# A change to a kernel

A Trainium2 kernel in raw Bass. Each change is traced through the code before it is run; then its result is given, and at the end why.

## The inputs

From the reference program:

~~~python
D_MODEL = 1024
BATCH = 1
SEQ = 512
DEPTH = 2
DEC_BATCH = 8
DEC_SEQ = 8
PAST_LEN = 256
PAGE_SIZE = 128
EPS = 1e-6
DN_HEADS = 4
DN_HEAD_DIM = 128
DN_WIDTH = DN_HEADS * DN_HEAD_DIM
CONV_WIDTH = 4
DN_CHUNK = 64
SWA_GROUPS = ((128, 1), (512, 4), (2048, 16))
N_SWA_GROUPS = len(SWA_GROUPS)
SWA_HEADS = 4
SWA_HEAD_DIM = 64
SWA_WIDTH = N_SWA_GROUPS * SWA_HEADS * SWA_HEAD_DIM
SWA_OUT = SWA_HEADS * SWA_HEAD_DIM
SWA_BLOCK = 128
ROPE_THETA = 10000.0
POOL_WINDOWS = (2, 4, 8, 16)
N_POOL_GROUPS = len(POOL_WINDOWS)
POOL_GROUP = 384
POOL_WIDTH = N_POOL_GROUPS * POOL_GROUP
POOL_BUF = max(POOL_WINDOWS) - 1
N_BRANCH = 3
IN_SIZES = (3 * DN_WIDTH, DN_WIDTH, DN_HEADS, DN_HEADS, 3 * SWA_WIDTH, POOL_WIDTH, N_BRANCH * D_MODEL)
IN_COLS = sum(IN_SIZES)
PEER_KEYS = 128
PEER_EXPERTS = PEER_KEYS * PEER_KEYS
PEER_HEADS = 8
PEER_TOPK = 16
PEER_DKEY = 256
PEER_BLOCK = 128
kernel_name = "hybrid_deltanet_dilated_pool_peer_step"
~~~

The reference program's inputs, by name, type and shape:

~~~text
x_prompt: float32 [1, 512, 1024]
x_sample: float32 [8, 8, 1024]
state_delta: float32 [2, 8, 4, 128, 128]
state_conv: float32 [2, 8, 3, 1536]
cache_win0: float32 [2, 8, 128, 2, 4, 64]
cache_win1: float32 [2, 8, 256, 2, 4, 64]
cache_win2: float32 [2, 8, 256, 2, 4, 64]
state_pool: float32 [2, 8, 15, 1536]
norm_mix: float32 [2, 1024]
w_in: float32 [2, 1024, 8968]
conv_w: float32 [2, 4, 1536]
a_log: float32 [2, 4]
dt_bias: float32 [2, 4]
dn_norm: float32 [2, 128]
w_pool: float32 [2, 4, 384, 384]
pool_scale: float32 [2, 1536]
w_branch: float32 [2, 2304, 1024]
w_out: float32 [2, 1024, 1024]
norm_ffn: float32 [2, 1024]
peer_query: float32 [2, 1024, 2048]
peer_subkeys: float32 [2, 2, 128, 128]
peer_up: float32 [2, 16384, 1024]
peer_down: float32 [2, 16384, 1024]
norm_final: float32 [1024]
~~~

## The kernel

This version passes the check below. Parts that the changes do not touch are left out, as marked.

~~~python
import itertools
import math
import numpy as np
from contextlib import ExitStack
import concourse.bass as bass
from concourse import mybir
F32 = mybir.dt.float32
U32 = mybir.dt.uint32
ALU = mybir.AluOpType
ACT = mybir.ActivationFunctionType
AX = mybir.AxisListType
D = 1024
DEPTH = 2
SEQ, NB, NT = 512, 8, 8
PAST = 256
EPS = 1e-6
H, HD = 4, 128
# ... lines 18 to 20 left out
SLOTS, SD = 4, 64
SW = len(GROUPS) * SLOTS * SD
# ... lines 23 to 30 left out
KEYS, PH, TOPK = 128, 8, 16
EXPERTS = KEYS * KEYS
NQ = PH * 2
P = 128
TILES = 5
KT = D // P
NS = NB * NT
TOK = SEQ + NS
HALF = TOK // 2
# ... lines 40 to 45 left out
def cols(n):
    return slice(n * P, n * P + ROWS[n])
# ... lines 48 to 57 left out
def constants():
# ... lines 59 to 74 left out
    seg = [(k >= q), (k <= q)]
    for _, dil in GROUPS[1:]:
# ... lines 77 to 79 left out
    t, quad = i[:, None] % NT, i[:, None] // 32
    seg = [np.arange(128)[None] >= t]
    for _, dil in GROUPS[1:]:
        seg.append((PAST + t - np.arange(PAST)[None]) % dil == 0)
    k = np.arange(32)[None]
    for _, dil in GROUPS:
# ... lines 86 to 93 left out
    put("count", np.tile(np.stack(cnt)[None], (P, 1, 1)))
# ... lines 95 to 113 left out
        self.pe_a = make("pe_a")
        self.pe_b = make("pe_b")
        self.pe_c = make("pe_c")
        self.pe_d = make("pe_d")
        self.pe_e = make("pe_e")
        self.act_a = make("act_a")
        self.act_b = make("act_b")
# ... lines 121 to 123 left out
        self.dve_a = make("dve_a")
        self.dve_b = make("dve_b")
        self.dve_c = make("dve_c")
# ... lines 127 to 188 left out
AT_MIX, AT_LATE, AT_WORK = 0, 8192, 16384
AT_OC = AT_WORK + 16384
class Room:
    def __init__(self, nc, at, end):
        self.nc, self.at, self.end = nc, at, end
    def __call__(self, name, shape, dt=F32):
        at = self.at
# ... lines 196 to 215 left out
def ident(g, rows=P):
    return table(g, "ident", rows)[:, 0:rows]
# ... lines 218 to 222 left out
    g.turn = 1 - g.turn
    g.s = g.sets[g.turn]
def clear_other_set(pool, g):
    for first, last in g.runs[1 - g.turn]:
        pool.sem_clear(range(first, last + 1))
def clear_single(pool, runs):
    for first, last in runs:
# ... lines 230 to 301 left out
        last = nc.tensor.matmul(part_b(g, u), weights(k), rhs(k)[:, HALF:TOK], start=k == 0, stop=k == nk - 1)
# ... lines 303 to 503 left out
def delta_chunks(nc, g, t, o, l, zT, cc, vecs, ab, heads, gb, sb, slab):
# ... lines 505 to 510 left out
    qT = lambda n, h: cc[:, h, cols(n)]
# ... lines 512 to 517 left out
    bank = lambda b, r, w: g.ps[0:r, b, 0:H * w].rearrange("p (h c) -> p h c", h=H)
    depth = [LEVELS, LEVELS, LEVELS, LEVELS, 3]
    steps = [[(n, k - 1 - n) for n in reversed(range(TILES)) if 0 <= k - 1 - n < depth[n]] for k in range(TILES + LEVELS)]
    units = [unit for step in steps for unit in step]
# ... lines 522 to 527 left out
    turn = lambda unit: units.index(unit) % 2 if units.index(unit) >= wide else 0
# ... lines 529 to 535 left out
    with nc.Block() as block:
        @block.tensor
        def _(pe):
# ... lines 539 to 568 left out
            def update(n, j):
# ... lines 570 to 588 left out
                if j > 0:
# ... lines 590 to 594 left out
                    last.then_inc(s.pe_b, 1)
# ... lines 596 to 619 left out
        def _(act):
            link = Link(act, s.link_act)
            act.wait_ge(s.dve_b, 1)
            link(nc.scalar.activation(ab[:, :, 0:4], ab[:, :, 0:4], ACT.Exp, scale=-1.0))
            link(nc.scalar.activation(heads[:, 0:4], heads[:, 0:4], ACT.Exp))
            nc.scalar.activation(gb[:, :, 4:8], ab[:, :, 4:8], ACT.Exp, scale=-1.0).then_inc(s.act_b, 1)
            nc.scalar.activation(ab[:, :, 0:4], ab[:, :, 0:4], ACT.Ln, bias=1.0).then_inc(s.act_b, 1)
            for u in range(2 * TILES):
                n, v = u // 2, u % 2
                act.wait_ge(s.pe_e, u + 1)
                nc.scalar.copy((vrow if v else krow)[0:ROWS[n], n, :], g.ps[0:ROWS[n], u % 2, :]).then_inc(s.act_e, 1)
            for k, step in enumerate(steps):
                if k < TILES:
# ... lines 633 to 636 left out
                    if n >= 2:
                        act.wait_ge(s.dve_c, n - 1)
                    nc.scalar.activation(egr[:, (n % 2) * 512:(n % 2) * 512 + H * r].rearrange("p (h c) -> p h c", h=H),
                                         bank(2, P, r), ACT.Exp).then_inc(s.act_c, 1)
                for n, j in step:
                    if j:
                        act.wait_ge(s.pe_a, mixed((n, j)))
                        if j > 1:
                            act.wait_ge(s.pe_b, mixed((n, j - 1)))
                        nc.scalar.copy(heads_of(mid, n), bank(mid_bank((n, j)), ROWS[n], ROWS[n])).then_inc(s.act_a, 1)
        @block.vector
        def _(dve):
# ... lines 649 to 654 left out
            nc.vector.tensor_tensor(a, a, cl[:, :, 0:4], ALU.max).then_inc(s.dve_b, 1)
            dve.wait_ge(s.act_b, 2)
# ... lines 657 to 670 left out
            def products(n):
                r = ROWS[n]
                dve.wait_ge(s.act_d, 2 * n + 2)
                dve.wait_ge(s.pe_d, n + 1)
                link(nc.vector.tensor_tensor(heads_of(low, n), heads_of(dec, n), bank(3, r, r), ALU.mult))
                link(nc.vector.tensor_tensor(heads_of(low, n), heads_of(low, n), bank(5, r, r), ALU.mult))
                nc.vector.tensor_tensor(heads_of(dec, n), heads_of(dec, n), bank(6, r, r), ALU.mult).then_inc(s.banks_read, 1)
# ... lines 678 to 686 left out
                nc.vector.tensor_tensor(cc[:, 0:H, cols(n)], cc[:, 0:H, cols(n)], e, ALU.mult).then_inc(s.dve_c, 1)
            def update(n, j):
                r = ROWS[n]
                if j < LEVELS - 1:
# ... lines 691 to 693 left out
                    nc.vector.tensor_tensor(heads_of(inv, n), bc(ident(g, r), 1, H) if j == 0 else heads_of(inv, n),
                                            bank(inv_bank((n, j)), r, r), ALU.subtract).then_inc(s.inv_done, 1)
                if j > 0:
                    dve.wait_ge(s.pe_b, mixed((n, j)))
                    nc.vector.tensor_tensor(heads_of(invT, n), heads_of(invT, n), bank(invT_bank((n, j)), r, r), ALU.subtract
                                            ).then_inc(s.dve_a, 1)
# ... lines 700 to 706 left out
        def _(pool):
# ... lines 708 to 714 left out
            def scale_rows(n):
                r = ROWS[n]
                pool.wait_ge(s.dve_c, n + 1)
# ... lines 718 to 722 left out
            for k, step in enumerate(steps):
                for n, j in step:
# ... lines 725 to 729 left out
                    else:
                        pool.wait_ge(s.pe_a, mixed((n, j - 1)))
# ... lines 732 to 756 left out
    with nc.Block() as block:
        @block.sync
        def _(sp):
# ... lines 760 to 762 left out
            sp.wait_ge(s.dve_b, 4)
            sp.dma_start(layer(o["delta_p"], l)[0].rearrange("h d e -> d h e"), state[:, 0]).then_inc(s.delta_stored, 16)
            for h in range(H):
                sp.wait_ge(s.dve_c, 2 * h + 2)
                sp.dma_start(sd_out[:, h].rearrange("b d e -> d b e"), st[:, h]).then_inc(s.delta_stored, 16)
        @block.tensor
        def _(pe):
            def carried(n):
                pe.wait_ge(s.dve_b, n)
# ... lines 772 to 788 left out
            def outputs(n):
# ... lines 790 to 798 left out
                last.then_inc(s.pe_d, 1)
# ... lines 800 to 808 left out
            def sample_rows(of):
# ... lines 810 to 814 left out
                last.then_inc(s.pe_b, 1)
# ... lines 816 to 820 left out
            def sample_queries():
                pe.wait_ge(s.act_b, 2)
                sample_rows(lambda h: cc[:, h, SEQ:TOK])
            def sample_values():
# ... lines 825 to 829 left out
                last.then_inc(s.pe_b, 1)
            def sample_outputs():
                pe.wait_ge(s.act_b, 5)
# ... lines 833 to 838 left out
                last.then_inc(s.pe_b, 1)
# ... lines 840 to 843 left out
            def sample_states(u):
# ... lines 845 to 847 left out
                if u >= 2:
                    pe.wait_ge(s.dve_c, u - 1)
                nc.tensor.matmul(g.ps[:, 5 + half, :], krow[own, 4, h * HD:(h + 1) * HD], spread_new[own, h].rearrange("p b e -> p (b e)"),
                                 start=True, stop=True).then_inc(s.pe_a, 1)
# ... lines 852 to 891 left out
        def _(pool):
# ... lines 893 to 902 left out
            pool.wait_ge(s.pe_b, 2)
            decayed(0)
            decayed(1)
            pool.wait_ge(s.act_b, 5)
# ... lines 907 to 914 left out
        def _(act):
# ... lines 916 to 920 left out
            def squares(n):
                act.wait_ge(s.pe_d, n + 1)
# ... lines 923 to 934 left out
            act.wait_ge(s.pe_b, 1)
            for half in range(2):
                nc.scalar.copy(carried_rows[:, half], g.ps[:, sample_bank[half], :]).then_inc(s.act_b, 1)
            squares(1)
            roots(1)
            act.wait_ge(s.pe_b, 2)
            for half in range(2):
                nc.scalar.copy(query_rows[:, half], g.ps[:, sample_bank[half], :]).then_inc(s.act_b, 1)
            act.wait_ge(s.pe_b, 3)
            nc.scalar.copy(sample_new, bank(6, NS, HD)).then_inc(s.act_b, 1)
            squares(2)
            roots(2)
            act.wait_ge(s.pe_b, 4)
# ... lines 948 to 953 left out
        def _(dve):
            link = Link(dve, s.link_dve)
            def new_values(n):
                dve.wait_ge(s.x_sum, n)
                dve.wait_ge(s.u_copied, n + 1)
                if n >= 3:
                    dve.wait_ge(s.pe_d, n - 1)
                nc.vector.tensor_tensor(vnew[:, n % 2], u_rows[:, n], bank(2, P, HD), ALU.add).then_inc(s.dve_d, 1)
            def next_state(n):
                dve.wait_ge(s.pe_c, n + 1)
                if n:
                    dve.wait_ge(s.pe_d, n)
                to = state[:, (n + 1) % 2]
                if n == 0:
                    nc.vector.tensor_copy(to, bank(4, P, HD)).then_inc(s.dve_b, 1)
# ... lines 969 to 975 left out
                last.then_inc(s.dve_b, 1)
# ... lines 977 to 990 left out
            def sample_state(u):
# ... lines 992 to 994 left out
                dve.wait_ge(s.pe_a, u + 1)
                nc.vector.tensor_tensor(part, part, g.ps[:, 5 + half, :].rearrange("p (b e) -> p b e", b=4), ALU.add).then_inc(s.dve_c, 1)
            for n in range(4):
                dve.wait_ge(s.u_sum, n + 1)
                nc.vector.tensor_copy(u_rows[:, n], bank(6 + n % 2, P, HD)).then_inc(s.u_copied, 1)
# ... lines 1000 to 1015 left out
            nc.vector.tensor_tensor(g.oa[:, :, cols(4)], bank(7, P, NS), z_of(4), ALU.mult).then_inc(s.link_dve, 1)
# ... lines 1017 to 1038 left out
class Gates:
# ... lines 1040 to 1053 left out
    def project(self, pe, v, bank=7, behind=0):
        nc, g, s = self.nc, self.g, self.g.s
        i, at = v // 2, v % 2 * HALF
# ... lines 1057 to 1060 left out
        for k in range(KT):
            last = nc.tensor.matmul(g.ps[:, bank, 0:HALF], self.ring[:, i % GATE_RING, k, :], g.hT[:, k, at:at + HALF],
                                    start=k == 0, stop=k == KT - 1)
        last.then_inc(s.gate_sum, 1)
    def copy(self, act, v, bank=7):
        g, s = self.g, self.g.s
        i, at = v // 2, v % 2 * HALF
        if v % 2 == 0 and (self.l or i >= GATE_OUT):
            act.wait_ge(s.gate_stored[i % GATE_OUT], 16 * (self.l * (GATE_UNITS // GATE_OUT) + i // GATE_OUT))
        act.wait_ge(s.gate_sum, self.l * 2 * GATE_UNITS + v + 1)
        self.nc.scalar.copy(self.out[:, i % GATE_OUT, at:at + HALF], g.ps[:, bank, 0:HALF]).then_inc(s.gate_copied, 1)
AT_VALUES, AT_SLAB = AT_LATE + 1536, AT_LATE + 4608
# ... lines 1073 to 1076 left out
def window_stage(nc, g, t, o, l, slots, slab):
    late, sb = g.space(AT_LATE), g.space(AT_WORK)
    vals_s, qkT_s = late("vals_s", [P, SW]), late("qkT_s", [P, 12, NS])
    vals = g.space(AT_VALUES)("vals", [P, 4, SW])
    gates = Gates(nc, g, t, l, sb)
    turned = sb.above()
    qkT = sb("qkT", [P, 12, SEQ])
    window_in(nc, g, t, o, l, slab, vals, vals_s, qkT, qkT_s, gates, sb.above())
# ... lines 1085 to 1087 left out
    window_prompt(nc, g, o, l, vals, vals_s, qkT, gates, caches, g.space(AT_PROMPT))
    next_semaphores(g)
    window_samples(nc, g, t, l, vals_s, qkT_s, gates, caches, turned, g.space(AT_VALUES), places, slots)
# ... lines 1091 to 1093 left out
def store_rows(eng, o, l, kv, rows, done):
    heads2 = lambda ap: ap.rearrange("b t v h d -> b t v (h d)")
    count = 0
    for i in range(3):
        for n in range(3 if i == 0 else 0, 4):
            at = n * P if i else 0
            eng.dma_start(heads2(layer(o[f"win{i}_p"], l))[0, at:at + P, kv], rows(n, i)).then_inc(done, 16)
            count += 16
        keep = min(GROUPS[i][0], PAST + NT)
        eng.dma_start(heads2(layer(o[f"win{i}_s"], l))[:, keep - NT:keep, kv], rows(4, i)).then_inc(done, 16)
        count += 16
    assert count == VALUE_STORES
def window_in(nc, g, t, o, l, slab, vals, vals_s, qkT, qkT_s, gates, sb):
# ... lines 1107 to 1113 left out
    value = lambda n: vals[:, n] if n < 4 else vals_s[0:NS]
    turned = lambda n: qkT[:, :, cols(n)] if n < 4 else qkT_s
    with nc.Block() as block:
        @block.sync
        def _(sp):
# ... lines 1119 to 1122 left out
            sp.wait_ge(s.dve_a, 2 * TILES)
            store_rows(sp, o, l, 0, lambda n, i: qk[0:ROWS[n], n, SW + i * 256:SW + (i + 1) * 256], s.keys_stored)
        @block.gpsimd
        def _(pool):
            clear_other_set(pool, g)
            pool.wait_ge(s.delta_stored, DELTA_STORES * (l + 1))
            for n in range(TILES):
                r = ROWS[n]
                pool.wait_ge(s.act_b, 3 * TILES + n + 1)
                if n >= 2:
                    pool.wait_ge(s.dve_a, 2 * (n - 1))
                nc.gpsimd.tensor_tensor(work(n, 2), half(n, 1), trig("sin", n), ALU.mult).then_inc(s.pool_a, 1)
                nc.gpsimd.tensor_tensor(work(n, 3), half(n, 1), trig("cos", n), ALU.mult).then_inc(s.pool_a, 1)
            for i in range(GATE_RING):
                gates.load(pool, i)
# ... lines 1138 to 1140 left out
        def _(pe):
            for i in range(6):
# ... lines 1143 to 1147 left out
                for n in range(TILES):
                    u = i * TILES + n
                    if u >= 4:
                        pe.wait_ge(s.act_b, u - 3)
                    for k in range(KT):
                        if n < 4:
                            last = nc.tensor.matmul(g.ps[0:P, u % 4, 0:WB], g.hT[:, k, cols(n)], w[:, k, :],
                                                    start=k == 0, stop=k == KT - 1)
                        else:
                            for a in range(2):
                                last = nc.tensor.matmul(g.ps[a * NS:(a + 1) * NS, u % 4, 0:WB // 2], g.hT[:, k, cols(n)],
                                                        w[:, k, a * (WB // 2):(a + 1) * (WB // 2)], start=k == 0, stop=k == KT - 1)
                    last.then_inc(s.pe_a, 1)
                    if i == 5:
                        pe.wait_ge(s.dve_a, 2 * n + 2)
                        for j in range(3):
# ... lines 1164 to 1166 left out
                            for c in range(4):
                                k = 4 * j + c
                                last = nc.tensor.transpose(g.ps[:, 4 + v % 4, c * P:c * P + ROWS[n]], qk[0:ROWS[n], n, k * P:(k + 1) * P],
                                                           ident(g, ROWS[n]))
                            last.then_inc(s.pe_b, 1)
                if i < 5:
                    pe.wait_ge(s.pe_a, (i + 1) * TILES)
                    pe.sem_inc(s.slab_free, 1)
        @block.scalar
        def _(act):
            for i in range(6):
                for n in range(TILES):
                    u, r = i * TILES + n, ROWS[n]
                    act.wait_ge(s.pe_a, u + 1)
                    dst = qk[0:r, n, i * WB:(i + 1) * WB] if i < 4 else value(n)[:, (i - 4) * WB:(i - 3) * WB]
                    if n < 4:
                        nc.scalar.copy(dst, g.ps[0:r, u % 4, 0:WB]).then_inc(s.act_b, 1)
                    else:
                        nc.scalar.copy(dst[:, 0:WB // 2], g.ps[0:NS, u % 4, 0:WB // 2]).then_inc(s.link_act, 1)
                        nc.scalar.copy(dst[:, WB // 2:WB], g.ps[NS:P, u % 4, 0:WB // 2]).then_inc(s.act_b, 1)
                    if i == 5 and n == 0:
                        act.wait_ge(s.delta_stored, DELTA_STORES * (l + 1))
                    for j in range(3 if i == 5 else 0):
                        v = 3 * n + j
                        act.wait_ge(s.pe_b, v + 1)
                        nc.scalar.copy(turned(n)[:, 4 * j:4 * j + 4, :],
                                       g.ps[:, 4 + v % 4, :].rearrange("p (k c) -> p k c", k=4)[:, :, 0:ROWS[n]]).then_inc(s.act_c, 1)
        @block.vector
        def _(dve):
            link = Link(dve, s.link_dve)
            dve.wait_ge(s.delta_stored, DELTA_STORES * (l + 1))
            for n in range(TILES):
                dve.wait_ge(s.act_b, 3 * TILES + n + 1)
                link(nc.vector.tensor_tensor(work(n, 0), half(n, 0), trig("cos", n), ALU.mult))
                link(nc.vector.tensor_tensor(work(n, 1), half(n, 0), trig("sin", n), ALU.mult))
                dve.wait_ge(s.pool_a, 2 * n + 2)
                nc.vector.tensor_tensor(half(n, 0), work(n, 0), work(n, 2), ALU.subtract).then_inc(s.dve_a, 1)
                nc.vector.tensor_tensor(half(n, 1), work(n, 1), work(n, 3), ALU.add).then_inc(s.dve_a, 1)
SEG = (0, 256, 768, 1280)
LEN_S = (128, 256, 256)
def window_prompt(nc, g, o, l, vals, vals_s, qkT, gates, caches, sb):
    s = g.s
    sc, pT = sb("sc", [P, 2, 1280]), sb("pT", [P, 2, 10, P])
    stat = sb("stat", [P, 2, 4])
    units = [(n, h) for n in range(4) for h in range(SLOTS)]
    qT = lambda n, i, h: qkT[(h % 2) * SD:(h % 2 + 1) * SD, 2 * i + h // 2, cols(n)]
    kTt = lambda m0, m1, i, h: qkT[(h % 2) * SD:(h % 2 + 1) * SD, 6 + 2 * i + h // 2, m0 * P:m1 * P]
    def segments(n):
        out, at = [], 0
        for i in range(3):
            m0 = max(0, n - 1) if i == 0 else 0
            w = (n + 1 - m0) * P
            out.append((i, m0, n + 1 - m0, at, SEG[i + 1] - w))
            at += w
# ... lines 1221 to 1226 stand in the diff
        def _(sp):
            store_rows(sp, o, l, 1, lambda n, i: (vals[:, n] if n < 4 else vals_s[0:NS])[:, i * 256:(i + 1) * 256], s.values_stored)
            sp.wait_ge(s.keys_stored, (l + 1) * VALUE_STORES)
            caches.ahead(sp)
        @block.gpsimd
        def _(pool):
            clear_other_set(pool, g)
            clear_single(pool, g.mixing_runs)
            for i in range(len(units)):
                gates.store(pool, i)
            pool.wait_ge(s.values_stored, (l + 1) * VALUE_STORES)
# ... lines 1238 to 1282 stand in the diff
        def _(act):
            quad = 0
            def exps(u):
                n, h = units[u]
                w = segments(n)[1]
                act.wait_ge(s.dve_d, u + 1)
                nc.scalar.activation(sc[:, u % 2, 0:w], sc[:, u % 2, 0:w], ACT.Exp, bias=stat[:, u % 2, 1:2], scale=SD ** -0.5,
                                     accum_out=stat[:, u % 2, 2:3]).then_inc(s.act_a, 1)
            exps(0)
            for u in range(len(units)):
# ... lines 1293 to 1320 stand in the diff
                dve.wait_ge(s.dve_a, u + 1)
                link(nc.vector.reduce_max(stat[:, u % 2, 0:1], sc[:, u % 2, 0:w], AX.X))
                nc.vector.tensor_scalar(stat[:, u % 2, 1:2], stat[:, u % 2, 0:1], -SD ** -0.5, None, ALU.mult).then_inc(s.dve_d, 1)
# ... lines 1324 to 1330 stand in the diff
                if u + 1 < len(units):
                    first(u + 1)
                dve.wait_ge(s.act_a, u + 1)
                link(nc.vector.reciprocal(stat[:, u % 2, 3:4], stat[:, u % 2, 2:3]))
                nc.vector.tensor_scalar(sc[:, u % 2, 0:w], sc[:, u % 2, 0:w], stat[:, u % 2, 3:4], None, ALU.mult).then_inc(s.dve_b, 1)
                if u % 2 == 0 and u:
                    last(u // 2 - 1)
            last(len(units) // 2 - 1)
QUAD = 4
KEY_RING = 3
S_CACHED, S_OWN = 5 * P, QUAD * NT
S_WIDTH = S_CACHED + 3 * S_OWN
S_UNITS = [(half, pair) for half in range(2) for pair in range(2)]
CACHE_TILES = [(0, 0), (1, 0), (1, 1), (2, 0), (2, 1)]
def cache_rows(t, l, i):
    return layer(t[f"cache_win{i}"], l).rearrange("b t v h d -> b t v (h d)")
class Caches:
    def __init__(self, g, t, l, sb):
        self.g, self.t, self.l = g, t, l
        self.keys = sb("kc", [P, KEY_RING, 5, 256])
        self.values = [sb("vc", [P, QUAD, 5, 256]), sb("vc", [P, QUAD, 5, 256])]
    def load_keys(self, sp, b, sem):
        for i, (j0, j1) in enumerate(((0, 1), (1, 3), (3, 5))):
            sp.dma_start(self.keys[:, b % KEY_RING, j0:j1],
                         cache_rows(self.t, self.l, i)[b, 0:(j1 - j0) * P, 0].rearrange("(m p) c -> p m c", p=P)).then_inc(sem, 16)
    def load_values(self, sp, half, sem):
        for j, (i, m) in enumerate(CACHE_TILES):
            sp.dma_start(self.values[half][:, :, j], cache_rows(self.t, self.l, i)[half * QUAD:(half + 1) * QUAD, m * P:(m + 1) * P, 1]
                         .rearrange("b p c -> p b c")).then_inc(sem, 16)
    def ahead(self, sp):
        for b in range(KEY_RING):
            self.load_keys(sp, b, self.g.s.loaded2)
        self.load_values(sp, 0, self.g.s.loaded2)
        sp.wait_ge(self.g.s.loaded2, 48 * KEY_RING + 80)
def window_samples(nc, g, t, l, vals_s, qkT_s, gates, caches, turned, low, high, slots):
    s = g.s
    kTc = turned("kTc", [P, 10 * QUAD, P])
    apart = low("apart", [P, 6, NB, QUAD, NT])
    pT = high("pT", [P, 2, 8, P])
    sc, stat = [low("sc", [P, S_WIDTH]), high("sc", [P, S_WIDTH])], low("stat", [P, 2, 4])
    key_rows = (s.slab0, s.slab1, s.map0)
    mask = table(g, "smask")
# ... lines 1373 to 1376 left out
    with nc.Block() as block:
        @block.gpsimd
        def _(pool):
            clear_other_set(pool, g)
            for i in range(first_gate // 2, GATE_UNITS):
                gates.store(pool, i)
        @block.sync
        def _(sp):
            for b in range(KEY_RING, NB):
                sp.wait_ge(s.pe_a, (10 * (b - KEY_RING) + 9) // 4 + 1)
# ... lines 1387 to 1391 left out
        def _(pe):
            def keys(q):
                if q >= 2:
                    pe.wait_ge((s.act_a, s.dve_a)[q % 2], (q - 2) // 2 + 1)
                for e in range(4 * q, 4 * q + 4):
# ... lines 1397 to 1399 left out
                    last = nc.tensor.transpose(g.ps[:, q % 2, (e % 4) * P:(e % 4 + 1) * P],
                                               caches.keys[:, b % KEY_RING, j, pair * P:(pair + 1) * P], ident(g))
                last.then_inc(s.pe_a, 1)
            def gate(i):
                gates.project(pe, first_gate + i, gate_bank(i), 1 if gate_bank(i - 1) != gate_bank(i) and i > 9 else 0)
            def scores(u):
                half, pair = S_UNITS[u]
                bank = score_bank(u)
                if pair == 0:
                    pe.wait_ge(s.act_a, 5 * (half + 1))
                    pe.wait_ge(s.dve_a, 5 * (half + 1))
                if u == 0:
                    pe.wait_ge(s.copied, 2)
                if u >= 2:
                    pe.wait_ge(s.act_c, u - 1)
                    pe.wait_ge(s.dve_c, u - 1)
                for j, (i, m) in enumerate(CACHE_TILES):
                    for c in range(QUAD):
                        to = g.ps[32 * c:32 * c + 32, bank + j // 4, (j % 4) * P:(j % 4 + 1) * P]
                        nc.tensor.matmul(to, apart[:, 2 * i + pair, half * QUAD + c].rearrange("p a t -> p (a t)"),
                                         kTc[:, 10 * c + 2 * j + pair, :], start=True, stop=True)
                for i in range(3):
                    for c in range(QUAD):
                        to = g.ps[32 * c:32 * c + 32, bank + 1, P + i * S_OWN:P + (i + 1) * S_OWN]
                        last = nc.tensor.matmul(to, apart[:, 2 * i + pair, half * QUAD + c].rearrange("p a t -> p (a t)"),
                                                qkT_s[:, 6 + 2 * i + pair, half * S_OWN:(half + 1) * S_OWN], start=True, stop=True)
                last.then_inc(s.pe_b, 1)
            def turn(u):
                half = S_UNITS[u][0]
                bank, own = score_bank(u), slice(half * S_OWN, (half + 1) * S_OWN)
                pe.wait_ge(s.dve_d, u + 1)
                for j in range(5):
                    nc.tensor.transpose(g.ps[:, bank + j // 4, (j % 4) * P:(j % 4 + 1) * P], sc[u % 2][:, j * P:(j + 1) * P], ident(g))
                for i in range(3):
                    last = nc.tensor.matmul(g.ps[own, bank + 1, (1 + i) * P:(2 + i) * P],
                                            sc[u % 2][:, S_CACHED + i * S_OWN:S_CACHED + (i + 1) * S_OWN], ident(g), start=True, stop=True)
                last.then_inc(s.pe_d, 1)
            def values(u):
                half, pair = S_UNITS[u]
                own = slice(half * S_OWN, (half + 1) * S_OWN)
                pe.wait_ge(s.act_c, u + 1)
                pe.wait_ge(s.dve_c, u + 1)
# ... lines 1442 to 1445 left out
                for i in range(3):
                    nc.tensor.matmul(g.ps[:, 2, 0:P], vals_s[own, i * 256 + pair * P:i * 256 + (pair + 1) * P], pT[own, u % 2, 5 + i, :],
                                     start=i == 0, stop=False)
                for c in range(QUAD):
                    for j in range(5):
                        last = nc.tensor.matmul(g.ps[:, 2, 32 * c:32 * c + 32], caches.values[half][:, c, j, pair * P:(pair + 1) * P],
                                                pT[:, u % 2, j, 32 * c:32 * c + 32], start=False, stop=j == 4 and c == QUAD - 1)
# ... lines 1453 to 1459 left out
            scores(0)
            scores(1)
# ... lines 1462 to 1465 left out
            turn(0)
# ... lines 1467 to 1472 left out
            turn(1)
# ... lines 1474 to 1478 left out
            scores(2)
            scores(3)
            gate(7)
            gate(8)
            turn(2)
            gate(9)
            values(2)
            turn(3)
# ... lines 1487 to 1491 left out
        def _(act):
            def keys(q):
                act.wait_ge(s.pe_a, q + 1)
                if q == 10:
                    act.wait_ge(s.pe_b, 2)
                nc.scalar.copy(key_group(q), g.ps[:, 0, :].rearrange("p (k c) -> p k c", k=4)).then_inc(s.act_a, 1)
            def gate(i):
                gates.copy(act, first_gate + i, gate_bank(i))
            def exps(u):
                act.wait_ge(s.dve_e, u + 1)
                nc.scalar.activation(sc[u % 2][:], sc[u % 2][:], ACT.Exp, bias=stat[:, u % 2, 1:2], scale=SD ** -0.5,
                                     accum_out=stat[:, u % 2, 2:3]).then_inc(s.act_b, 1)
            def turned(u):
                act.wait_ge(s.pe_d, u + 1)
                if u >= 2:
                    act.wait_ge(s.pe_e, u - 1)
                nc.scalar.copy(pT[:, u % 2, 0:4], g.ps[:, score_bank(u), :].rearrange("p (k c) -> p k c", k=4)).then_inc(s.act_c, 1)
# ... lines 1509 to 1537 left out
        def _(dve):
            link = Link(dve, s.link_dve)
            def keys(q):
                dve.wait_ge(s.pe_a, q + 1)
                if q == 11:
                    dve.wait_ge(s.pe_b, 2)
                nc.vector.tensor_copy(key_group(q), g.ps[:, 1, :].rearrange("p (k c) -> p k c", k=4)).then_inc(s.dve_a, 1)
            def first(u):
                bank = score_bank(u)
                dve.wait_ge(s.pe_b, u + 1)
                if u >= 2:
                    dve.wait_ge(s.pe_d, u - 1)
                nc.vector.tensor_tensor(sc[u % 2][:, 0:512], g.ps[:, bank, :], mask[:, 0:512], ALU.add).then_inc(s.dve_b, 1)
                nc.vector.tensor_tensor(sc[u % 2][:, 512:S_WIDTH], g.ps[:, bank + 1, 0:S_WIDTH - 512], mask[:, 512:S_WIDTH], ALU.add
                                        ).then_inc(s.dve_b, 1)
                dve.wait_ge(s.dve_b, 2 * u + 2)
                link(nc.vector.reduce_max(stat[:, u % 2, 0:1], sc[u % 2][:], AX.X))
                nc.vector.tensor_scalar(stat[:, u % 2, 1:2], stat[:, u % 2, 0:1], -SD ** -0.5, None, ALU.mult).then_inc(s.dve_e, 1)
            def normalise(u):
                dve.wait_ge(s.act_b, u + 1)
                link(nc.vector.reciprocal(stat[:, u % 2, 3:4], stat[:, u % 2, 2:3]))
                nc.vector.tensor_scalar(sc[u % 2][:], sc[u % 2][:], stat[:, u % 2, 3:4], None, ALU.mult).then_inc(s.dve_d, 1)
            def turned(u):
                half, bank = S_UNITS[u][0], score_bank(u) + 1
                own = slice(half * S_OWN, (half + 1) * S_OWN)
                dve.wait_ge(s.pe_d, u + 1)
                if u >= 2:
                    dve.wait_ge(s.pe_e, u - 1)
                nc.vector.tensor_copy(pT[:, u % 2, 4], g.ps[:, bank, 0:P]).then_inc(s.link_dve, 1)
                link.n += 1
                nc.vector.tensor_copy(pT[own, u % 2, 5:8], g.ps[own, bank, P:4 * P].rearrange("p (k c) -> p k c", k=3)).then_inc(s.dve_c, 1)
                dve.wait_ge(s.link_dve, link.n)
            def out(u):
                half, pair = S_UNITS[u]
                at = SEQ + half * S_OWN
# ... lines 1573 to 1622 left out
def pool_stage(nc, g, t, o, l, oc, slots, merge):
# ... lines 1624 to 1639 left out
    with nc.Block() as block:
        @block.sync
        def _(sp):
# ... lines 1643 to 1649 left out
            sp.wait_ge(s.pe_d, 6)
# ... lines 1651 to 1655 left out
            sp.wait_ge(s.pe_d, 12)
# ... lines 1657 to 1666 left out
        def _(pool):
# ... lines 1668 to 1673 left out
            for k in range(G):
                i = k % 2
                pool.wait_ge(s.dve_a, 6 * k + 6)
# ... lines 1677 to 1682 left out
        def _(pe):
            def old_rows(k):
# ... lines 1685 to 1687 left out
                elif k == 1:
                    pe.wait_ge(s.dve_b, 1)
# ... lines 1690 to 1694 left out
                last.then_inc(s.pe_b, 1)
            def tails(k):
                pe.wait_ge(s.pool_a, 2 * k + 2)
                pe.wait_ge(s.dve_b, min(k + 2, G))
# ... lines 1699 to 1701 left out
            def maps(k):
                pe.wait_ge(maps_in[k % 2], 16 * (k // 2 + 1))
                pe.wait_ge(s.dve_c, 3 * k + 3)
                for c in range(3):
                    for a in range(2):
# ... lines 1707 to 1712 left out
                        last.then_inc(s.pe_d, 1)
            def raw(p):
# ... lines 1715 to 1720 left out
                if p >= 2:
                    pe.wait_ge(s.act_a, p - 1)
                    pe.wait_ge(s.dve_a, 2 * (p - 1))
# ... lines 1724 to 1727 left out
                last.then_inc(s.pe_a, 1)
                if p % 4 == 3:
                    pe.wait_ge(s.pe_a, p + 1)
# ... lines 1731 to 1746 left out
        def _(act):
            def raw(p):
                k, c = p // 3, unit(p)[1]
                if k >= 2:
                    act.wait_ge(s.dve_c, 3 * (k - 1))
                    act.wait_ge(s.pool_a, 2 * (k - 1))
                act.wait_ge(s.pe_a, p + 1)
                nc.scalar.copy(ext[:, k % 2, c, PBUF:PBUF + HALF], bank_a(p)).then_inc(s.act_a, 1)
            def rows(k):
                gi = group(k)
                act.wait_ge(s.pe_c, k + 1)
                nc.scalar.copy(new[:, gi * PG:(gi + 1) * PG], g.ps[0:PBUF + NS, 7, 0:PG]).then_inc(s.act_c, 1)
            def scale(k):
                for c in range(3):
                    u = 3 * group(k) + c
                    for a in range(2):
                        m = 6 * k + 2 * c + a
                        act.wait_ge(s.pe_d, m + 1)
# ... lines 1765 to 1777 left out
        def _(dve):
            link = Link(dve, s.link_dve)
            o_c, _ = CONST["count"]
            def old_rows(k):
                dve.wait_ge(s.pe_b, k + 1)
                if k >= 2:
                    dve.wait_ge(s.pool_a, 2 * (k - 1))
                nc.vector.tensor_copy(ext[:, k % 2, :, UP:UW].rearrange("p c (b j) -> p c b j", b=NB)[:, :, :, 0:PBUF],
                                      g.ps[:, 7, 0:360].rearrange("p (c b j) -> p c b j", c=3, b=NB)).then_inc(s.dve_b, 1)
            def raw(p):
                k, c = p // 3, unit(p)[1]
                dve.wait_ge(s.pe_a, p + 1)
                nc.vector.tensor_copy(ext[:, k % 2, c, PBUF + HALF:UP], bank_b(p)[:, 0:SEQ - HALF]).then_inc(s.dve_a, 1)
                nc.vector.tensor_copy(smp(k % 2, c)[:, :, PBUF:], bank_b(p)[:, SEQ - HALF:HALF].rearrange("p (b j) -> p b j", b=NB)
                                      ).then_inc(s.dve_a, 1)
            def means(p):
# ... lines 1794 to 1796 left out
                dve.wait_ge(s.dve_a, 2 * p + 2)
                dve.wait_ge(s.dve_b, k + 1)
# ... lines 1799 to 1803 left out
                if k >= 2:
                    dve.wait_ge(s.pe_d, 6 * (k - 1))
# ... lines 1806 to 1813 left out
                nc.vector.tensor_tensor(d[:, 0:16], d[:, 0:16], e[:, PBUF:PBUF + 16], ALU.subtract).then_inc(s.dve_c, 1)
# ... lines 1815 to 1842 left out
class Output:
# ... lines 1844 to 1852 left out
        self.units = len(self.columns)
    def place(self, n):
        return self.ORDER.index(n)
    def added(self, n):
        return 2 * (self.place(n) + 1)
    def bank(self, n, i):
# ... lines 1859 to 1867 left out
    def turn(self, pe, n):
        nc, g, s, v, r = self.nc, self.g, self.g.s, self.place(n), ROWS[n]
        pe.wait_ge(s.normed, v + 1)
        if v >= 2:
            pe.wait_ge(s.hT_a, v - 1)
            pe.wait_ge(s.hT_b, v - 1)
        for k in range(KT):
            last = nc.tensor.transpose(g.ps[:, 2 * (v % 2) + k // 4, (k % 4) * P:(k % 4) * P + r], self.rows[0:r, n, k * P:(k + 1) * P], ident(g, r))
        last.then_inc(s.turned, 1)
# ... lines 1877 to 1932 left out
    def vector(self, dve, link):
# ... lines 1934 to 1946 left out
        for v, n in enumerate(self.ORDER):
            r, root = ROWS[n], self.ss[0:ROWS[n], n:n + 1]
            for i in range(2):
                part = g.x[0:r, n, i * 512:(i + 1) * 512]
                dve.wait_ge(s.out_sum, 2 * v + (2 if n == 4 else i + 1))
                at = i * NS if n == 4 else 0
                nc.vector.tensor_tensor(part, part, g.ps[at:at + r, self.bank(n, i), :], ALU.add).then_inc(s.x_added, 1)
# ... lines 1954 to 1964 left out
class Late:
    def __init__(self, room):
        self.places = room[:].rearrange("p (i d) -> p i d", i=LATE)
        parts, at = [], 0
# ... lines 1969 to 1977 left out
        self.nc, self.g, self.sc, self.sc0, self.ids, self.gates = nc, g, sc, sc0, ids, gates
        self.top, self.at = sb("top", [P, 2, TOPK]), sb("at", [P, 2, TOPK], U32)
# ... lines 1980 to 2034 left out
CHOICES = PH * TOPK
# ... lines 2036 to 2043 left out
EARLY, LATE = 8, 4
# ... lines 2045 to 2051 left out
PLACE = [place_of(q) for q in range(PAIRS)]
# ... lines 2053 to 2055 left out
def score_expert_stage(nc, g, t, l, rows, sc, sc0, ids, gates, router, late, w_q, out, sb):
# ... lines 2057 to 2059 left out
    early, qT = g.space(AT_WORK)("early", [P, EARLY, 2 * D]), sb("qT", [P, 2, TOK])
    dot, gel, weight = (sb(name, [P, 2, GROUP]) for name in ("dot", "gel", "weight"))
    diag = sb("diag", [P, DIAGS, P])
    place = lambda q: early[:, PLACE[q]] if PLACE[q] < EARLY else late.places[:, PLACE[q] - EARLY]
# ... lines 2064 to 2078 left out
    with nc.Block() as block:
# ... lines 2080 to 2144 left out
        def _(act):
# ... lines 2146 to 2154 left out
            def scores(u):
                act.wait_ge(s.pe_b, u + 1)
                if u >= 2:
                    if u >= 4:
                        act.wait_ge(s.routed, TOGETHER * (u // 2 - 2) + 1)
                    nc.scalar.copy(sc0[:, u // 2 % 2, u % 2, :], g.ps[:, 6, 0:P]).then_inc(s.scored0, 1)
                nc.scalar.copy(sc[:, 0:3, u, :], g.ps[:, 6, P:].rearrange("p (n k) -> p n k", n=3)).then_inc(s.scored, 1)
                nc.scalar.copy(sc[0:NS, 3, u, :], g.ps[0:NS, 7, 0:P]).then_inc(s.scored, 1)
# ... lines 2163 to 2210 left out
        def _(pe):
# ... lines 2212 to 2224 left out
            def scores(u):
                pe.wait_ge(s.act_a, asked(u))
                if u:
                    pe.wait_ge(s.scored, 2 * u)
                pe.wait_ge(s.scored0, max(u, 2))
                for n in range(1 if u < 2 else 0, TILES):
                    last = nc.tensor.matmul(g.ps[0:ROWS[n], 6 + n // 4, (n % 4) * P:(n % 4 + 1) * P], qT[:, u % 2, cols(n)],
                                            late.keysT[:, u % 2, :], start=True, stop=True)
                last.then_inc(s.pe_b, 1)
# ... lines 2234 to 2285 left out
def build(nc, t, o):
    with ExitStack() as ctx:
        g = State()
        sb = lambda name, shape, dt=F32: ctx.enter_context(nc.sbuf_tensor(fresh(name), shape, dt))
# ... lines 2290 to 2306 left out
        (keep, _), (mixing, of_mixing), (experts, of_experts) = common(), common(), common()
# ... lines 2308 to 2315 left out
        g.sets, g.runs, g.turn = [made for made, _ in pairs], [runs for _, runs in pairs], 0
# ... lines 2317 to 2321 left out
        g.before = sb("before", [P, 1])
# ... lines 2323 to 2325 left out
        g.ps = ctx.enter_context(nc.psum_tensor("ps", [P, 8, 512], F32))
# ... lines 2327 to 2339 left out
        for l in range(DEPTH):
# ... lines 2341 to 2351 left out
            rows, ids, gates = ffn("rows", [P, TILES, D]), ffn("ids", [P, TILES, CHOICES], U32), ffn("gates", [P, TILES, CHOICES])
            sc, sc0 = g.space(AT_MIX)("sc", [P, TILES - 1, NQ, KEYS]), ffn("sc", [P, 2, 2, KEYS])
# ... lines 2354 to 2393 left out
~~~

## The check

Each version is built for the chip and then run in the instruction-level simulator with its race detector on. The run must end, and the outputs must be finite and agree with the reference within bounds. A version can fail by a data race, a semaphore race, a deadlock, NaN or inf, wrong values, a read of memory that it has not written, or a refusal by the build. The simulator fills memory that was never written with NaN and refuses most reads of bytes that still belong to an earlier tile.

## Change 1, to the kernel above

~~~diff
--- before.py
+++ after.py
@@ -1221,6 +1221,8 @@
         return out, at
     tiles_of = lambda n: [(i, m0 + j) for i, m0, m, _, _ in segments(n)[0] for j in range(m)]
     quads = list(itertools.accumulate(-(-len(tiles_of(n)) // 4) for n, _ in units))
+    place = lambda a, i: 3 * a + i
+    quad_bank, value_bank, value_at = 6, 3, slice(256, 256 + P)
     mask = table(g, "amask")
     with nc.Block() as block:
         @block.sync
@@ -1238,45 +1240,50 @@
         @block.tensor
         def _(pe):
             quad = [0]
-            def scores(u):
-                n, h = units[u]
-                if u >= 1:
-                    pe.wait_ge(s.dve_a, u)
-                for i, m0, m, at, _ in segments(n)[0]:
-                    last = nc.tensor.matmul(g.ps[:, i, 0:m * P], qT(n, i, h), kTt(m0, m0 + m, i, h), start=True, stop=True)
+            def scores(v):
+                n, h0 = units[2 * v]
+                if v:
+                    pe.wait_ge(s.dve_a, 2 * v)
+                seg = segments(n)[0]
+                for x in range(3):
+                    for a in range(2):
+                        i, m0, m = seg[(1, 2, 0)[(x + a) % 3]][0:3]
+                        last = nc.tensor.matmul(g.ps[:, place(a, i), 0:m * P], qT(n, i, h0 + a), kTt(m0, m0 + m, i, h0 + a), start=True, stop=True)
                 last.then_inc(s.pe_a, 1)
+            def turn(u, q):
+                m = min(4, len(tiles_of(units[u][0])) - 4 * q)
+                if m <= 0:
+                    return
+                if quad[0]:
+                    pe.wait_ge(s.act_b, quad[0])
+                for j in range(4 * q, 4 * q + m):
+                    last = nc.tensor.transpose(g.ps[:, quad_bank, (j - 4 * q) * P:(j - 4 * q + 1) * P], sc[:, u % 2, j * P:(j + 1) * P], ident(g))
+                last.then_inc(s.pe_b, 1)
+                quad[0] += 1
             def weigh(u):
-                n, h = units[u]
-                tiles = tiles_of(n)
+                pe.wait_ge(s.dve_b, u + 1)
+                turn(u, 0)
+                if u % 2 == 0 and u + 2 < len(units):
+                    scores(u // 2 + 1)
                 gates.project(pe, 2 * u)
-                pe.wait_ge(s.dve_b, u + 1)
-                for q in range(0, len(tiles), 4):
-                    if quad[0] >= 2:
-                        pe.wait_ge(s.act_b, quad[0] - 1)
-                    for j in range(q, min(q + 4, len(tiles))):
-                        last = nc.tensor.transpose(g.ps[:, 3 + quad[0] % 2, (j - q) * P:(j - q + 1) * P],
-                                                   sc[:, u % 2, j * P:(j + 1) * P], ident(g))
-                    last.then_inc(s.pe_b, 1)
-                    quad[0] += 1
-                if u + 2 < len(units):
-                    scores(u + 2)
+                turn(u, 1)
                 gates.project(pe, 2 * u + 1)
+                turn(u, 2)
                 if u % 2:
                     values(u // 2)
             def values(v):
                 n, h0 = units[2 * v]
                 tiles = tiles_of(n)
                 pe.wait_ge(s.act_b, quads[2 * v + 1])
-                if v >= 2:
-                    pe.wait_ge(s.dve_c, v - 1)
+                if v:
+                    pe.wait_ge(s.dve_c, v)
                 for j, (i, m) in enumerate(tiles):
                     for a in range(2):
                         at = i * 256 + (h0 + a) * SD
-                        last = nc.tensor.matmul(g.ps[a * SD:(a + 1) * SD, 5 + v % 2, 0:P], vals[:, m, at:at + SD], pT[:, a, j, :],
+                        last = nc.tensor.matmul(g.ps[a * SD:(a + 1) * SD, value_bank, value_at], vals[:, m, at:at + SD], pT[:, a, j, :],
                                                 start=j == 0, stop=j == len(tiles) - 1)
                 last.then_inc(s.pe_c, 1)
             scores(0)
-            scores(1)
             for u in range(len(units)):
                 weigh(u)
         @block.scalar
@@ -1293,28 +1300,29 @@
                 n, h = units[u]
                 if u + 1 < len(units):
                     exps(u + 1)
-                gates.copy(act, 2 * u)
                 count = segments(n)[1] // P
                 if u >= 2:
                     act.wait_ge(s.pe_c, u // 2)
-                for q in range(0, count, 4):
-                    m = min(4, count - q)
-                    act.wait_ge(s.pe_b, quad + 1)
-                    nc.scalar.copy(pT[:, u % 2, q:q + m, :], g.ps[:, 3 + quad % 2, 0:m * P].rearrange("p (k c) -> p k c", k=m)
-                                   ).then_inc(s.act_b, 1)
-                    quad += 1
-                gates.copy(act, 2 * u + 1)
+                for q in range(3):
+                    m = min(4, count - 4 * q)
+                    if m > 0:
+                        act.wait_ge(s.pe_b, quad + 1)
+                        nc.scalar.copy(pT[:, u % 2, 4 * q:4 * q + m, :], g.ps[:, quad_bank, 0:m * P].rearrange("p (k c) -> p k c", k=m)
+                                       ).then_inc(s.act_b, 1)
+                        quad += 1
+                    if q < 2:
+                        gates.copy(act, 2 * u + q)
         @block.vector
         def _(dve):
             link = Link(dve, s.link_dve)
             def first(u):
                 n, h = units[u]
                 seg, w = segments(n)
-                dve.wait_ge(s.pe_a, u + 1)
+                dve.wait_ge(s.pe_a, u // 2 + 1)
                 if u >= 2:
                     dve.wait_ge(s.pe_b, quads[u - 2])
                 for i, m0, m, at, mk in seg:
-                    last = nc.vector.tensor_tensor(sc[:, u % 2, at:at + m * P], g.ps[:, i, 0:m * P], mask[:, mk:mk + m * P], ALU.add)
+                    last = nc.vector.tensor_tensor(sc[:, u % 2, at:at + m * P], g.ps[:, place(u % 2, i), 0:m * P], mask[:, mk:mk + m * P], ALU.add)
                     if i < 2:
                         link(last)
                 last.then_inc(s.dve_a, 1)
@@ -1324,7 +1332,7 @@
             def last(v):
                 n, h0 = units[2 * v]
                 dve.wait_ge(s.pe_c, v + 1)
-                nc.vector.tensor_copy(g.ob[:, h0 // 2, cols(n)], g.ps[:, 5 + v % 2, 0:P]).then_inc(s.dve_c, 1)
+                nc.vector.tensor_copy(g.ob[:, h0 // 2, cols(n)], g.ps[:, value_bank, value_at]).then_inc(s.dve_c, 1)
             first(0)
             for u in range(len(units)):
                 w = segments(units[u][0])[1]
~~~

### Trace

1. Hunks in the diff's order.
   - Setup: `place(a, i) = 3*a + i` (banks 0..5), `quad_bank` 6, `value_bank` 3, `value_at` columns 256..383.
   - `scores(v)` now makes both heads of a pair, with one `pe_a` increment per pair.
   - `turn(u, q)` transposes one quad of tiles into bank 6 and increments `pe_b`.
   - `weigh(u)` interleaves turns, scores and gate projections.
   - `values(v)` writes bank 3 after `dve_c >= v`. `scores(1)` at the start is gone.
   - Scalar: three quads with the gate copies between them, reading bank 6.
   - Vector: `first` waits for `pe_a >= u//2+1` and reads `place(u%2, i)`. `last` reads bank 3.

2. Shapes.
   - For n=0 the segments are 1, 1, 1 tiles (3 in all). For n=1 they are 2, 2, 2 (6), for n=2 they are 2, 3, 3 (8), and for n=3 they are 2, 4, 4 (10).
   - Segment i=0 is at most 256 columns wide, so in bank 3 (a=1, i=0) scores take columns 0..255 and values take 256..383.
   - The bytes are disjoint and the bank is the same. The widest score is 512 columns, exactly one bank.
   - Quads per unit are 1, 2, 2, 3, so three calls of `turn` cover all of them and `quads` agrees.

3. Could the paired score matmuls write one bank from two row tiles? Even h uses partitions 0..63 and odd h 64..127.
   - The order is a0/i1, a1/i2, a0/i2, a1/i0, a0/i0, a1/i1, in banks 1, 5, 2, 3, 0, 4.
   - Head 0 stays in banks 0..2 and head 1 in 3..5. No bank is shared between the row tiles.

4. Do the start flags in bank 3 damage the value sums? The Trainium skill's PSUM page says a first matmul clears the written bits over the bank and quadrants, not the data.
   - The value group is issued contiguously in `values(v)`. No `scores` call falls inside it, and MATMULs keep program order.
   - Its two heads write partitions 0..63 and 64..127, which are separate quadrants. The sums are intact.

5. Can the new order hang?
   - Unit 0: `scores(0)` gives `pe_a`=1. `first(0)` and `first(1)` need only 1, so `dve_a` reaches 2 and normalising gives `dve_b`=1. `turn(0,0)` then runs, and `scores(1)` needs `dve_a >= 2`, already met.
   - Unit 2: `scores(2)` needs `dve_a >= 4`. `first(3)` precedes `dve_b`=3 on Vector, so it is met.
   - Last pair: unit 14 skips `scores`. Unit 15 turns three quads, and `values(7)` needs `dve_c >= 7`, which `last(6)` gives in Vector iteration 14, before `dve_b`=15.
   - Scalar's order of copy 0, gate 2u, copy 1, gate 2u+1, copy 2 matches Tensor's. No cycle appears in the printed waits. The lines left out of `project` stand between its header and the matmuls.

6. Is bank 6 reused safely? `turn` waits `act_b >= quad[0]`, so every previous copy has completed. `pT` reuse waits on `pe_c >= u//2` for u>=2. `sc[u%2]` reuse waits on `pe_b >= quads[u-2]`. All three close.

7. Are score banks rewritten only after being read? `scores(v)` waits `dve_a >= 2v`, so `first(2v-1)` and everything before it has finished reading banks 0..5. This does not cover the value reader `last(v-2)`, which Vector issues after `first(2v-1)`.

8. What orders Vector's value read in bank 3 with the next scores into bank 3? `last(v)` is called in iteration u=2v+2, after the increment of `dve_b`. For u=2:
   - Vector: `first(3)` brings `dve_a` to 4, normalising brings `dve_b` to 3, then `last(0)` copies bank 3, columns 256..383, and increments `dve_c` to 1.
   - Tensor: `pe.wait_ge(s.dve_b, 3)`, `turn(2,0)` with its `act_b` wait, then `scores(2)` behind `dve_a >= 4`.
   - Both thresholds are met by instructions before `last(0)`. The `act_b` wait concerns earlier Scalar copies, which do not follow `last(0)` either.
   - The first Tensor wait on `dve_c >= 1` is in `values(1)`, in `weigh(3)`, later than these scores. The fourth score matmul writes bank 3 on all 128 partitions while `last(0)` may be reading it. No printed wait orders the pair.

9. Is the reverse pair ordered, Tensor's values against Vector's scores in bank 3? Take u=13, pair 6, n=3.
   - `turn(13,2)` raises `pe_b` to `quads[13]`. Vector has finished iteration 13 and waits in `first(15)` for `pe_a >= 8`, already given by `scores(7)` in `weigh(12)`, and for `pe_b >= quads[13]`. If iteration 14 has not reached that point, Vector comes to it later.
   - That indexing needs correction: `first(15)` is called in iteration 14, after `first(14)` in iteration 13. `first(15)` needs `act_a >= 14`, `dve_b`=14 and `pe_b >= quads[13]`, so all of these can hold here.
   - It then reads `g.ps[:, 3, 0:256]` first. Tensor's `values(6)` needs only `act_b >= quads[13]` and `dve_c >= 6`, the latter from `last(5)` in iteration 12.
   - The same transpose that frees Vector also frees Scalar's copy, after which Tensor writes bank 3. Neither engine waits for the other, so this pair is unordered as well.

10. Do disjoint columns excuse it? The PSUM page of the Trainium skill says collisions go by bank and 32-partition quadrant, not by address. A Tensor write against a Vector read of the same bank raises the error even at disjoint columns. Both pairs span every quadrant. The old layout held scores in 0..2, quads in 3..4 and values in 5..6, so no value bank met a score bank.

11. Weighing. Arithmetic, counts, accumulation and progress hold. The fault is bank 3, shared by head-1 scores and values, with `last(0)` against `scores(2)` unordered first and `first(2v+3)` against `values(v)` next. The absence of order holds on every schedule, while physical overlap depends on timing. The forecast is a PSUM bank conflict reported as a data race, with the remaining doubt being whether the detector sees the overlap.

Verdict before the run: it fails with a data race (chance of passing: 13 in 100).

### Result

The version failed with a data race.

~~~text
PsumBankConflict: PSUM bank conflict (core 0): PE WRITE(ps) and the earlier DVE READ(ps) both use PSUM bank 3, partitions 0-31, and nothing orders them: the earlier instruction is DVE instruction #362 and engine PE is only synchronized with DVE instructions through #361.
Prior Instruction I-4293 : DVE TensorTensor wait:S[pe_b_0]>=2 out=[dt.float32@sc_1_3335_set+1280:[[2560, 128], [1, 128]]] in=[dt.float32@ps_set+1536:[[4096, 128], [1, 128]], dt.float32@consts_sb_1_set+1792:[[4280, 128], [1, 128]]] op=AluOpType.add  update:S[link_dve_0]++1
Current Instruction I-3484 :  PE Matmult wait:S[act_b_0]>=2 out=[dt.float32@ps_set+1792:[[4096, 64], [1, 128]]] in=[dt.float32@pT_1_3336_set:[[2560, 128], [1, 128]], dt.float32@vals_1_2707_set:[[3072, 128], [1, 64]]] start_tensor_calc=True stop_tensor_calc=False tile_size=(128, 64) tile_position=(0, 0) 
~~~

## Trying a fix

Step 9 found this: DVE #362 is `first(3)` reading bank 3 from +1536, and the PE write at +1792 is `values(0)`, behind only `act_b>=2`. `values(v)` needs `dve_a` through `first(2v+3)`; step 8's pair needs `dve_c` in `scores`.

~~~diff
--- before.py
+++ after.py
@@ -1245,4 +1245,6 @@
                 if v:
                     pe.wait_ge(s.dve_a, 2 * v)
+                if v >= 2:
+                    pe.wait_ge(s.dve_c, v - 1)
                 seg = segments(n)[0]
                 for x in range(3):
@@ -1276,4 +1278,5 @@
                 tiles = tiles_of(n)
                 pe.wait_ge(s.act_b, quads[2 * v + 1])
+                pe.wait_ge(s.dve_a, min(2 * v + 4, len(units)))
                 if v:
                     pe.wait_ge(s.dve_c, v)
~~~

Each write of bank 3 now follows Vector's last read there. `first(2v+3)` needs `scores(v+1)` and the turns of unit 2v+1, both ahead of `values(v)`; `last(v)` needs only `values(v)` and unit 2v+2 normalised, so neither wait closes a cycle. The cap of 16 serves the last pair. The remaining risk is a later fault that this one hid, perhaps in the gate projections, whose left-out waits are unseen. Chance of passing: 88 in 100.

The patched version passed the check.

The run confirms that the two waits together pass; neither was tested alone, and the patched version was not run on a chip. The `dve_a` wait in `values` orders the reported pair, the `dve_c` wait in `scores` step 8's. "behind only `act_b>=2`" fits `values(0)`'s own wait; Tensor had also waited for `dve_b >= 2` in `weigh(1)`, ahead of `turn(1, 0)`. The shared bank stays. Given up is any overlap of `values(v)` with the three adds of `first(2v+3)`, of which only the first reads bank 3, and of `scores(v)` with `last(v-2)`.

## Why change 1 failed

The deciding rule comes from the message and from the Trainium skill's PSUM page: engines are kept apart by bank and quadrant, so disjoint columns do not help. By that page a chip is harmed if the two overlap: an error is raised and the colliding read mostly returns wrong data. Before change 1, values lay in banks `5 + v % 2`, away from scores in 0 to 2.

The trace in hindsight. The forecast was right. Step 9 decided it: its pair `first(2v+3)` against `values(v)` is the reported one, at v=0.

Step 5 is false in "which `last(6)` gives in Vector iteration 14, before `dve_b`=15": iteration 14 increments `dve_b` to 15 and then calls `last(6)`, so it comes before `dve_b`=16. The absence of a hang there stands.

Step 11 is false in "`last(0)` against `scores(2)` unordered first": `values(0)` is issued in `weigh(1)`, `scores(2)` in `weigh(2)`. Step 9's "That indexing needs correction" is false as well: its first bullet already puts `first(15)` after iteration 13. Its conclusion stands.

The result settles step 11's doubt whether the detector sees the overlap. Step 8's pair is a real second fault by the printed waits, though no run shows it by itself.

To carry over. When a change packs two kinds of PSUM result into one bank at disjoint columns, check every pair of accesses by different engines to that bank and quadrant for an order, by one wait or a chain of waits, including each kind's reader against the other kind's writer.
